# A change to a kernel

A Trainium2 kernel in Tile. Each change is traced through the code before it is run; then its result is given, and at the end why.

## The inputs

From the reference program:

~~~python
D_MODEL = 1024
BATCH = 1
SEQ = 256
DEPTH = 2
GRID_W = 64
CTX_LEN = 256
HEAD_DIM = 64
ROPE_THETA = 10000.0
EPS = 1e-6
N_SUB = 3
N_MOD = 3 * N_SUB
D_FF = 2816
S5_WIDTH = D_MODEL // 2
S5_GROUP = 16
S5_GROUPS = S5_WIDTH // S5_GROUP
S5_STATE = 64
S5_MIN_STEP = 1e-3
S5_MAX_STEP = 1e-1
GA_HEADS = (D_MODEL // 2) // HEAD_DIM
GA_KV = GA_HEADS // 4
AB_IN = S5_WIDTH + (GA_HEADS + 2 * GA_KV) * HEAD_DIM
Q_BLOCK = 128
WIN_HEADS = D_MODEL // HEAD_DIM
WIN_KV = WIN_HEADS // 4
WINDOW = 128
WIN_BLOCK = 128
WIN_IN = (WIN_HEADS + 2 * WIN_KV) * HEAD_DIM
N_EVEN = (DEPTH + 1) // 2
N_ODD = DEPTH // 2
kernel_name = 'hybrid_s5_gqa_swa_macaron_dit'
_drawn_inputs = setup_inputs
def setup_inputs(seed: int = 0) -> dict:
    key = jax.random.key(seed)
    ks = iter(jax.random.split(key, 32))
    f32 = jnp.float32
    def nrm(shape, scale):
        return scale * jax.random.normal(next(ks), shape, f32)
    d = D_MODEL
    g, p, hh = S5_GROUPS, S5_STATE, S5_GROUP
    return {
        'x': nrm((BATCH, SEQ, d), 1.0),
        'c': nrm((BATCH, d), 1.0),
        'ctx': nrm((BATCH, CTX_LEN, d), 1.0),
        'c_ctx': nrm((d,), 1.0),
        'mod_w': nrm((DEPTH, d, N_MOD * d), 0.5 * d ** -0.5),
        'mod_b': nrm((DEPTH, N_MOD * d), 0.01),
        'norm_g': 1.0 + nrm((DEPTH, N_SUB, d), 0.02),
        'ffn_wg': nrm((DEPTH, 2, d, D_FF), d ** -0.5),
        'ffn_wu': nrm((DEPTH, 2, d, D_FF), d ** -0.5),
        'ffn_wd': nrm((DEPTH, 2, D_FF, d), D_FF ** -0.5),
        'w_out': nrm((DEPTH, d, d), d ** -0.5),
        'qk_norm': 1.0 + nrm((DEPTH, 2, HEAD_DIM), 0.02),
        'ab_w_in': nrm((N_EVEN, d, AB_IN), d ** -0.5),
        's5_lam_re': -0.5 + nrm((N_EVEN, 2, g, p), 0.01),
        's5_lam_im': jnp.pi * jnp.arange(p, dtype=f32) + nrm((N_EVEN, 2, g, p), 0.01),
        's5_b_re': nrm((N_EVEN, 2, g, p, hh), (2 * hh) ** -0.5),
        's5_b_im': nrm((N_EVEN, 2, g, p, hh), (2 * hh) ** -0.5),
        's5_c_re': nrm((N_EVEN, 2, g, hh, p), p ** -0.5),
        's5_c_im': nrm((N_EVEN, 2, g, hh, p), p ** -0.5),
        's5_log_step': jax.random.uniform(next(ks), (N_EVEN, 2, g), f32,
                                          math.log(S5_MIN_STEP), math.log(S5_MAX_STEP)),
        's5_d': nrm((N_EVEN, S5_WIDTH), 1.0),
        's5_glu_w': nrm((N_EVEN, 2, S5_WIDTH, S5_WIDTH), S5_WIDTH ** -0.5),
        'win_w_in': nrm((N_ODD, d, WIN_IN), d ** -0.5),
        'win_sink': nrm((N_ODD, WIN_HEADS), 0.5),
    }
def setup_inputs(seed=0):
    import zlib
    import numpy as np
    out = dict(_drawn_inputs(seed))
    spreads = {}
    factors = {'mod_b': 5.682,
     'norm_g': 8.0,
     'qk_norm': 8.0,
     's5_lam_re': 64.0,
     's5_lam_im': 37.736,
     's5_b_re': 51.808,
     's5_b_im': 53.976,
     's5_c_re': 53.112,
     's5_c_im': 55.536,
     's5_log_step': 42.336,
     'win_sink': 8.0}
    for name, (base, spread) in spreads.items():
        noise = np.random.default_rng([zlib.crc32(name.encode()), seed]).standard_normal(out[name].shape)
        drawn = base * np.exp(spread * noise) if base else spread * noise
        out[name] = jnp.asarray(drawn.astype(out[name].dtype))
    for name, factor in factors.items():
        out[name] = (out[name] * factor).astype(out[name].dtype)
    return out
~~~

## The kernel

This version passes the check below. Parts that the changes do not touch are left out, as marked.

~~~python
import math
from contextlib import ExitStack
import numpy as np
import concourse.bass as bass
import concourse.tile as tile
from concourse import mybir
from concourse._compat import with_exitstack
from concourse.masks import make_identity
F32 = mybir.dt.float32
F32R = mybir.dt.float32r
BF16 = mybir.dt.bfloat16
AF = mybir.ActivationFunctionType
# ... lines 13 to 17 left out
KT = D // 128
# ... lines 19 to 22 left out
CTX, LAT = 0, 1
SPAN = [slice(0, 256), slice(256, 512)]
NEG = -1e30
def raw_ap(t, offset, pattern):
    return bass.AP(tensor=t.tensor, offset=t.offset + offset, ap=[list(p) for p in pattern])
@with_exitstack
def hybrid_kernel(ctx: ExitStack, tc: tile.TileContext, x, c, ctx_in, c_ctx, mod_w, mod_b, norm_g, ffn_wg, ffn_wu,
# ... lines 30 to 32 left out
    V, S, G, T = nc.vector, nc.scalar, nc.gpsimd, nc.tensor
    dbg = dbg or {}
    def pool(name, bufs=1, **kw):
        return ctx.enter_context(tc.tile_pool(name=name, bufs=bufs, **kw))
# ... lines 37 to 43 left out
    LOG = (6,)
    LOG = [(("wkv", 1), ("wq", 0, 0), ("wq", 0, 1), ("wq", 1, 0), ("wq", 1, 1), ("wo1", 0), ("wo1", 1))[i] for i in LOG]
# ... lines 46 to 56 left out
    TLS = (3, 3)
    SF = (1, 1)
    SO = 1
    MA = 2
    MW = 2
# ... lines 62 to 68 stand in the diff
    WX = 1
    WS = 2
    PG = 1
    ST = (1, 1)
    WK0 = 7
    RM = {(0,2):1,(1,0):1,(2,0):1,(2,2):1,(3,2):1,(4,0):1}
    FL = (1, 3)
    SPL = (1, 1, 1, 1)
    LT = 0
    GT = 3
# ... lines 79 to 85 stand in the diff
    const = pool("const")
# ... lines 87 to 92 stand in the diff
    def ps(name, tag="mm", shape=(128, 512)):
# ... lines 94 to 99 stand in the diff
    V.memset(ones, 1.0)
    mhalf = const.tile([128, 1], F32, name="mhalf")
    V.memset(mhalf, -0.5)
    small = {}
    def small_loads():
# ... lines 105 to 119 left out
    for s_ in range(2):
# ... lines 121 to 126 left out
    def small_cols():
# ... lines 128 to 130 left out
        S.activation(silc[:, :, 0:2], colsA[:, 0:16].rearrange("p (s k) -> p k s", s=2), AF.Silu)
# ... lines 132 to 137 left out
    class Operand:
        def __init__(self, name):
            self.name, self.t = name, [None, None]
            for half in range(2):
                self.renew(half)
        def renew(self, half, dtype=F32R):
            n = "%s%d" % (self.name, half)
            self.t[half] = hpool.tile([128, 2, 4, 256], dtype, name=n, tag=n)
            return self.t[half]
        def __getitem__(self, ix):
            return self.t[ix[2] // 4][ix[:2] + (ix[2] % 4,) + ix[3:]]
    hh, hl = Operand("hh"), Operand("hl")
    def both(p):
        return p.rearrange("p (a b) -> p a b", a=2)
    def tokens(t):
        return t // 2, slice((t % 2) * 128, (t % 2 + 1) * 128)
    bg = []
    lo_q = []
    def tick(hold=False):
        for _ in range(1):
            if not hold:
                flush()
            for _ in range(lo_rate[0]):
                if lo_q:
                    lo_q.pop(0)[1]()
            for g in list(bg):
                if next(g, "end") == "end":
                    bg.remove(g)
    lo_rate = [2]
# ... lines 167 to 174 left out
        for _ in g:
            n += 1
        if g in bg:
            bg.remove(g)
    def split(dst_hi, dst_lo, src, eng=None):
# ... lines 180 to 185 stand in the diff
    def fetch():
        while st["fetched"] < len(plan) and st["fetched"] < st["released"] + RB:
            i = st["fetched"]
            kind, key, a, b, srcs = plan[i]
            raw = ring.tile([128, 2048], F32, name="raw", tag="raw", bufs=RB)
            rv = raw[:, 0:a * b].rearrange("p (a b) -> p a b", a=a)
            for dst, src in srcs(rv):
                nc.sync.dma_start(dst, src)
            raws[i] = rv
            st["fetched"] += 1
    def prep(upto):
        while st["prepped"] <= upto and st["prepped"] < st["fetched"]:
            i = st["prepped"]
            kind, key, a, b, srcs = plan[i]
# ... lines 200 to 220 stand in the diff
        while lo_q and lo_q[0][0] <= i:
            lo_q.pop(0)[1]()
    def run_mods(n=None):
        while st["cur"] < len(plan) and plan[st["cur"]][0] == "m" and n != 0:
            n = None if n is None else n - 1
            i = st["cur"]
            fetch()
            mod_chunk(plan[i][1], raws.pop(i))
            st["cur"] += 1
            st["released"] += 1
            fetch()
    def ahead():
        i = st["cur"]
        while i < len(plan) and plan[i][0] != "w":
            i += 1
        prep(i)
    def use_raw(key):
        fetch()
        i = next(i for i in raws if plan[i][1] == key)
        return raws.pop(i)
    def done_raw():
        st["released"] += 1
        fetch()
    def use(key, pre=True, mods=True):
        if mods:
            run_mods()
        while plan[st["cur"]][0] == "s":
            st["cur"] += 1
        i = st["cur"]
        assert plan[i][1] == key, (plan[i][1], key)
        fetch()
        prep(i)
        lo_done(i)
        st["cur"] += 1
        if pre:
            ahead()
        return prepped.pop(i)
    def w_spec(key, w, r0, nr, c0, ncol):
        plan.append(("w", key, nr, ncol, lambda rv: [
# ... lines 260 to 266 left out
    def spread(specs, mods):
# ... lines 268 to 270 left out
        for i, sp in enumerate(specs):
# ... lines 272 to 349 left out
    def mod_gen(l, js, alloc, width):
# ... lines 351 to 353 left out
        raw, ma = {}, {}
# ... lines 355 to 362 left out
        for i, (j, c0, k) in enumerate(items):
            load(i + ahead_)
            for s_ in streams[j]:
                if s_ == streams[j][0] or (k % 2 and width == 1024):
                    yield
                if k == 0:
                    ma[c0, s_] = alloc("ma", c0 * 2 + s_)
                    V.tensor_scalar(ma[c0, s_], raw[i], silc[:, k, s_:s_ + 1], None, op0=OP.mult)
                else:
                    V.scalar_tensor_tensor(ma[c0, s_], raw[i], silc[:, k, s_:s_ + 1], ma[c0, s_], op0=OP.mult, op1=OP.add)
            raw.pop(i)
            if k == KT - 1 and c0 == n - 1:
# ... lines 375 to 377 left out
                for s_ in streams[j]:
                    for g in range(4):
                        c1, o = divmod(g * 256, width)
                        T.matmul(pm[32 * g:32 * g + 32, 0:256], one2[:, s_], ma[c1, s_][:, o:o + 256],
                                 start=s_ == streams[j][0], stop=s_ == LAT, tile_position=(0, 32 * g))
# ... lines 383 to 386 left out
    def sq_part(d, s_):
        late = sq_late.setdefault(s_, [])
        if d == 0:
            acc[s_] = tt("acc%d" % s_, [128, 256], bufs=1)
            S.activation(acc[s_], xT[:, d, SPAN[s_]], AF.Square)
# ... lines 392 to 395 left out
        S.activation(sq, xT[:, d, SPAN[s_]], AF.Square)
        late.append(sq)
    def norm_gen(l, s, s_, wait=NW, lag=1):
# ... lines 399 to 402 left out
        for t in range(2):
            for i, a in enumerate(parts):
# ... lines 405 to 408 left out
        G.tensor_tensor(rr, rs, mhalf.to_broadcast([128, 2]), op=OP.pow)
# ... lines 410 to 415 left out
        for i in range(KT + lag):
            if i < KT:
                assert (l, 3 * s, i) in mod_done and (l, 3 * s + 1, i) in mod_done
                h[i] = tt("h", [128, 256], tag="hh2", bufs=3)
                V.scalar_tensor_tensor(h[i], xT[:, i, sl], m[:, l, 3 * s + 1, i, s_:s_ + 1], pn[:, 0:256],
                                       op0=OP.mult, op1=OP.mult)
                if lag == 0:
                    yield
            k = i - lag
            if k >= 0:
                b = m[:, l, 3 * s, k, s_:s_ + 1]
                S.activation(hh[:, s_, k], h[k], AF.Identity, bias=b)
                if k % 2 == 0 or lag == 0:
                    V.scalar_tensor_tensor(hl[:, s_, k], h[k], b, hh[:, s_, k].bitcast(F32), op0=OP.add, op1=OP.subtract)
                else:
                    G.tensor_add(h[k], h[k], b.to_broadcast([128, 256]))
                    G.tensor_sub(hl[:, s_, k], h[k], hh[:, s_, k].bitcast(F32))
                yield k
    class Norm:
        def __init__(self, l, s, streams=(CTX, LAT), wait=NW, lag=1):
            self.k = {s_: -1 for s_ in streams}
            self.g = {s_: self.run(l, s, s_, (wait[0] + (len(streams) == 2 and wait[0] > 0 and s_ == LAT), wait[1]), lag)
                      for s_ in streams}
        def run(self, l, s, s_, wait, lag):
            for k in norm_gen(l, s, s_, wait, lag):
# ... lines 441 to 449 stand in the diff
            while self.k[s_] < k:
                next(self.g[s_])
            if k == KT - 1 and self.g[s_] in bg:
                bg.remove(self.g[s_])
        def need_both(self, k):
            for s_ in (CTX, LAT):
                next(self.g[s_])
            for s_ in (CTX, LAT):
                self.need(s_, k)
    def residual(d, psrc, l, j, s_):
        if (l, j, d) not in mod_done:
            flush()
        assert (l, j, d) in mod_done
        sl = SPAN[s_]
        V.scalar_tensor_tensor(xT[:, d, sl], psrc, m[:, l, j, d, s_:s_ + 1], xT[:, d, sl], op0=OP.mult, op1=OP.add)
    def hidden_post(hid, pg, pu, w):
        sg = tt("sg", [128, 512], tag="full", bufs=3)[:, 0:w]
        S.activation(sg, pg, AF.Silu)
# ... lines 468 to 475 left out
    def ffn(l, i, nm, hid, nxt, whole=False):
        mj = 2 if i == 0 else 8
        halves = (None,) if whole else (CTX, LAT)
        for f0, n in FG:
            hidden = []
            for fp in range(f0 // 2, (f0 + n) // 2):
                pss = [ps("pu") for _ in range(4)]
                fsl = [slice(0, 128), slice(128, 256)]
                if fp == 0:
                    if whole:
                        if not SO:
                            run_mods(1)
                        for e in ST:
                            lo_q.pop(0)[1]((V, G)[e])
                        flush()
                        nm.need_both(0)
                        ahead()
                        nm.need_both(1)
                        lo_done(st["cur"])
# ... lines 495 to 498 left out
                    for k, z in steps if whole else ():
                        for s_ in (CTX, LAT):
                            nm.need(s_, k)
# ... lines 502 to 518 left out
                    for hi_ in () if whole else halves:
                        for zs in ((0, 1), (2, 3)):
                            if cu is None and zs[0] == 2:
                                cu = use(("u", l, i, fp), pre=False)
                            for k in range(KT):
                                nm.need(hi_, k)
                                for z in zs:
                                    w = cg if z < 2 else cu
                                    mm3(pss[z][:, SPAN[hi_]], (w[0][:, k, fsl[z % 2]], w[1][:, k, fsl[z % 2]]),
                                        (hh[:, hi_, k], hl[:, hi_, k]), k == 0, k == KT - 1)
                                if hi_ == CTX and zs[0] == 0 and k in FK:
# ... lines 530 to 532 left out
                            if hi_ == 1 and zs[0] == 0:
                                ahead()
                    if not whole:
                        rests = [hidden_post(hid, pss[z], pss[2 + z], 512) for z in range(2)]
                else:
                    rests = []
                    for half, key in enumerate("gu"):
                        w = use((key, l, i, fp))
                        for f in range(2):
                            z = half * 2 + f
                            for k in range(KT):
                                mm3(both(pss[z]), (w[0][:, k, fsl[f]], w[1][:, k, fsl[f]]), (hh[:, :, k], hl[:, :, k]),
# ... lines 545 to 553 left out
            if f0 < 18:
                for dp in range(4):
                    cd = use(("d", l, i, f0, dp))
                    pds = [ps("pd") for _ in range(2)]
                    def part(e, f):
                        es = slice(e * 128, (e + 1) * 128)
                        mm3(pds[e], (cd[0][:, f, es], cd[1][:, f, es]), hidden[f], f == 0, f == n - 1)
                    for e in range(2):
                        for f in range(n - 1 if dp == 0 else n):
                            part(e, f)
                        if dp and e == 0:
                            for s_ in (CTX, LAT):
# ... lines 566 to 571 left out
                    for e in range(2) if dp == 0 else (1,):
                        for s_ in (CTX, LAT):
                            residual(dp * 2 + e, pds[e][:, SPAN[s_]], l, mj, s_)
                    calm_tick()
            else:
# ... lines 577 to 582 stand in the diff
                def part(s_, d, fs):
                    cd = cds[d // 4]
                    es = slice((d % 4) * 128, (d % 4 + 1) * 128)
                    if (s_, d) not in pds:
                        pds[s_, d] = ps("pd")
                    for f in fs:
                        mm3(pds[s_, d][:, 0:256], (cd[0][:, f, es], cd[1][:, f, es]),
                            (hidden[f][0][:, SPAN[s_]], hidden[f][1][:, SPAN[s_]]), f == 0, f == n - 1)
                for d in range(LD):
                    part(CTX, d, range(n - 1))
                for o, (s_, d) in enumerate(order):
# ... lines 594 to 604 stand in the diff
                return nx
    def ffn_last(l, i, nm, hid, gB, xo):
        NP = DFF // 256
        accs = []
        def down(fp, hd):
# ... lines 610 to 612 left out
            order = [(f, t, slice(hf * 512, hf * 512 + 512)) for f in range(2) for t in range(2) for hf in range(2)]
            if fp == NP - 1:
                order = [(f, t, hs) for t in range(2) for hs in (slice(0, 512), slice(512, 1024)) for f in range(2)]
            for f, t, hs in order:
                tl = slice(t * 128, (t + 1) * 128)
# ... lines 618 to 626 left out
        for fp in range(NP):
# ... lines 628 to 630 left out
            fsl = [slice(0, 128), slice(128, 256)]
            if fp == 0:
                for half, key in enumerate("gu"):
                    w = use((key, l, i, fp))
                    for k in range(KT):
                        nm.need(LAT, k)
                        for f in range(2):
                            mm3(pu[f][:, half], (w[0][:, k, fsl[f]], w[1][:, k, fsl[f]]),
                                (hh[:, LAT, k], hl[:, LAT, k]), k == 0, k == KT - 1)
# ... lines 640 to 645 left out
            else:
                for half, key in enumerate("gu"):
                    w = use((key, l, i, fp))
                    for f in range(2):
                        for k in range(KT):
                            mm3(pu[f][:, half], (w[0][:, k, fsl[f]], w[1][:, k, fsl[f]]),
                                (hh[:, LAT, k], hl[:, LAT, k]), k == 0, k == KT - 1)
# ... lines 653 to 657 left out
            if prev is not None:
# ... lines 659 to 665 left out
    def attn_loads():
        nc.gpsimd.dma_start(gains, raw_ap(qk_norm, 0, [[0, 128], [1, 256]]).rearrange("p (l z d) -> p l z d", l=2, z=2))
        nc.gpsimd.dma_start(sinkb[:, 0], raw_ap(win_sink, 0, [[0, 128], [1, 16]]))
        nc.gpsimd.dma_start(rp, rope.rearrange("(t p) z -> p t z", p=128))
    def rope_tables(l):
        for z in range(2):
            for hf in range(2):
                hs = slice(hf * 32, hf * 32 + 32)
                ho = slice(32 - hf * 32, 64 - hf * 32)
# ... lines 675 to 677 left out
    masks = const.tile([128, 3, 128], BF16, name="masks")
    sinkb = const.tile([128, 2, 16], F32, name="sinkb")
    def win_masks():
# ... lines 681 to 686 left out
        G.tensor_copy(masks[:, 0:2], mf)
        G.tensor_copy(masks[:, 2], ident)
        G.tensor_scalar(sinkb[:, 1], sinkb[:, 0], -1.0, None, op0=OP.mult)
    scr = const.tile([128, 1], F32, name="scr")
    def warm(f):
        S.activation(scr, ones, f)
    def rope_from(psrc, nh, l, z, t, eng=V):
# ... lines 694 to 697 left out
        for h in range(nh):
            S.activation(sq[:, h * 64:(h + 1) * 64], pv[:, h], AF.Square, accum_out=ss[:, h:h + 1])
        y = tt("hy", [128, 512], tag="h", bufs=2)[:, 0:w].rearrange("p (h d) -> p h d", d=64)
        if t is None:
            V.tensor_mul(y, pv, gains[:, l, z, None, :].to_broadcast([128, nh, 64]))
        else:
            t2 = tt("ht2", [128, 512], tag="full", bufs=3)[:, 0:w].rearrange("p (h d) -> p h d", d=64)
            for hf in range(2):
                hs = slice(hf * 32, hf * 32 + 32)
                ho = slice(32 - hf * 32, 64 - hf * 32)
                V.tensor_mul(t2[:, :, hs], pv[:, :, ho], ropeS[:, z, None, t, hs].to_broadcast([128, nh, 32]))
            V.tensor_mul(y, pv, ropeC[:, z, None, t, :].to_broadcast([128, nh, 64]))
            eng.tensor_add(y, y, t2)
        return y, ss[:, 0:nh]
    ready = set()
    def q_gen(ap, psrc, l, t, qT, h0, tok, rq, lag=1, eng=V, wait=1, ce=V):
        y, ss = rope_from(psrc, 8, l, 0, t, eng)
        for _ in range(wait):
            yield
        G.tensor_scalar(ss, ss, 64.0 / HD, 64.0 * EPS, op0=OP.mult, op1=OP.add)
        G.tensor_tensor(rq[:, 0], ss, mhalf.to_broadcast([128, 8]), op=OP.pow)
# ... lines 719 to 725 stand in the diff
            yield
        for i0 in (0, 4):
            pt = ps("pqt", "tp")
            for i in range(4):
                T.transpose(pt[:, i * 128:(i + 1) * 128],
                            hls[i0 // 4][:, i].rearrange("p a d -> p (a d)").bitcast(F32), ident)
            S.copy(qT[:, h0 + i0:h0 + i0 + 4, tok], pt.rearrange("p (h q) -> p h q", h=4))
        ready.add(("q", l, h0, tok.start))
    def k_gen(ap, psrc, nh, l, t, kTh, kTl, tok, lag=(1, 1)):
        y, ss = rope_from(psrc, nh, l, 1, t)
        G.tensor_scalar(ss, ss, 1.0 / HD, EPS, op0=OP.mult, op1=OP.add)
        r = tt("hr", [128, nh])
        G.tensor_tensor(r, ss, mhalf.to_broadcast([128, nh]), op=OP.pow)
        for _ in range(lag[0]):
            yield
# ... lines 741 to 747 stand in the diff
            hls.append(hl)
        for _ in range(lag[1]):
            yield
        for i0 in range(0, nh, 2):
            pt = ps("pkt", "tp")
            for i in range(2):
                for z in range(2):
                    T.transpose(pt[:, (z * 2 + i) * 128:(z * 2 + i + 1) * 128],
                                hls[i0 // 2][:, i, 2 * z:2 * z + 2].rearrange("p a d -> p (a d)").bitcast(F32), ident)
# ... lines 757 to 763 stand in the diff
        def scores(u, kvl):
            qcol, kvp, hg0, nkb, msk = units[u]
            nk = nkb * 128
            kv = kvp * 2 + kvl
            l = 0 if sinkb is None else 1
            assert ("q", l, (kv * 4 + hg0) // 8 * 8, qcol.start) in ready
            assert all(("k", l, b * 128) in ready for b in range(nkb))
            scs = []
            mx = tt("mx", [128, 8], bufs=3)
            for i in range(2):
                h = kv * 4 + hg0 + i
                sc = ps("sc")
                T.matmul(sc[:, 0:nk], qT[:, h, qcol], kTh[:, kv, 0:nk], start=True, stop=False)
                if msk is not None:
                    T.matmul(sc[:, msk[1] * 128:(msk[1] + 1) * 128], mask[:, 2], mask[:, msk[0]], start=False, stop=False)
                T.matmul(sc[:, 0:nk], qT[:, h, qcol], kTl[:, kv, 0:nk], start=False, stop=True)
# ... lines 780 to 782 left out
        def softmax(u, kvl, prev):
            if (u, kvl) in state:
                qcol, kvp, hg0, nkb, msk = units[u]
                nk = nkb * 128
                scs, mx, _ = state[u, kvl]
                hs = slice((kvp * 2 + kvl) * 4 + hg0, (kvp * 2 + kvl) * 4 + hg0 + 2)
                rqu = rq[:, qcol.start // 128]
                V.tensor_mul(mx[:, 2:4], mx[:, 0:2], rqu[:, 1, hs])
                if sinkb is not None:
                    V.tensor_tensor(mx[:, 2:4], mx[:, 2:4], sinkb[:, 1, hs], op=OP.min)
                    G.tensor_add(mx[:, 4:6], mx[:, 2:4], sinkb[:, 0, hs])
# ... lines 794 to 800 stand in the diff
                    P.append(p)
                if sinkb is not None:
                    S.activation(sm[:, 2:4], mx[:, 4:6], AF.Exp)
                state[u, kvl] = [P, sm]
            if prev in state:
                P, sm = state[prev]
                nk = units[prev[0]][3] * 128
                if sinkb is not None:
                    V.tensor_add(sm[:, 0:2], sm[:, 0:2], sm[:, 2:4])
                V.reciprocal(sm[:, 4:6], sm[:, 0:2])
                for i in range(2):
                    if sinkb is None and i == 0:
                        S.activation(P[i][:, 0:nk], P[i][:, 0:nk], AF.Copy, scale=sm[:, 4:5])
                        continue
                    (G if i else V).tensor_scalar(P[i][:, 0:nk], P[i][:, 0:nk], sm[:, 4 + i:5 + i], None, op0=OP.mult)
        def transposes(u, kvl):
            P, sm = state[u, kvl]
            nkb = units[u][3]
            pts = pt_slots[pt_n[0] % len(pt_slots)]
            pt_n[0] += 1
            for i in range(2):
                pt = ps("ppt", "tp")
                for kb in range(nkb):
                    T.transpose(pt[:, kb * 128:(kb + 1) * 128], P[i][:, kb * 128:(kb + 1) * 128], ident)
                S.copy(pts[:, 0:nkb, i * 128:(i + 1) * 128], pt[:, 0:nkb * 128].rearrange("p (b q) -> p b q", b=nkb))
            state[u, kvl] = pts
        def values(u):
            qcol, kvp, hg0, nkb, msk = units[u]
# ... lines 829 to 834 left out
            for i in range(2):
                hi, lo = dst(u, i)
                V.tensor_copy(hi, po[:, i * 128:(i + 1) * 128])
                V.tensor_sub(lo, po[:, i * 128:(i + 1) * 128], hi.bitcast(F32))
        n = len(subs)
        l = 0 if sinkb is None else 1
        TL, dp, sf = TLS[l], DP[l], SF[l]
        for s_ in range(n + TL):
# ... lines 843 to 857 left out
    tab_d = dram.tile([2, 128, 2, 1024], F32, name="tab_d")
    tp_d = dram.tile([240, 512], F32, name="tp_d")
    u_d = dram.tile([512, 512], F32, name="u_d")
    def me_ap(blk, z):
# ... lines 862 to 869 stand in the diff
            t2, e2 = t if t2 is None else t2, e2 or e
            e.tensor_mul(orr, ar, br)
            e.tensor_mul(t, ai, bi)
            e.tensor_sub(orr, orr, t)
# ... lines 874 to 878 left out
        def out_dma(dst, src):
            late.append((dst, src))
# ... lines 881 to 883 left out
        rowsP = pt_("rowsP", [32, 3, 128], tag="ats", bufs=2)
        rowsS = pt_("rowsS", [64, 3, 128], tag="Et0")
        lsP = pt_("lsP", [32, 2])
        lsS = pt_("lsS", [64, 1])
        for i, src in enumerate((lam_re, lam_im)):
            dma(rowsP[:, i, :], src[0].rearrange("r (q a) p -> (r q) (a p)", a=2))
            for z in range(2):
                dma(rowsS[:, i, 64 * z:64 * z + 64], src[0].rearrange("r g p -> (r g) p"))
# ... lines 892 to 910 left out
        lam = pt_("lam", [128, 3, 96], tag="ks1")
# ... lines 912 to 916 left out
        s0 = pt_("s0", [128, 5, 96], tag="CT0")
        s1 = pt_("s1", [128, 5, 96], tag="CT1")
# ... lines 919 to 922 left out
        G.tensor_tensor(er, ee.to_broadcast(W), xr, op=OP.pow)
# ... lines 924 to 951 left out
        S.activation(sh, th, AF.Sin, scale=0.5)
# ... lines 953 to 955 left out
        V.tensor_scalar(cs, sh, 1.0, None, op0=OP.add)
# ... lines 957 to 1000 left out
        for i in range(5):
            if i % 2:
                yield
            nxt = [pt_("us%d%d" % (i, z), U32) for z in range(2)]
# ... lines 1005 to 1046 left out
        st = slice(32, 96)
# ... lines 1048 to 1059 left out
        for r in range(2):
# ... lines 1061 to 1084 left out
            for blk in range(8 + LAG):
# ... lines 1086 to 1108 left out
                if blk >= LAG:
# ... lines 1110 to 1116 left out
                    ats = pt_("ats", [128, 512], bufs=2)
# ... lines 1118 to 1215 left out
    def mixer_ab(nm, ap, nxt):
# ... lines 1217 to 1220 left out
        for s_ in (CTX, LAT):
# ... lines 1222 to 1263 left out
        def s5t(name, bufs=1):
# ... lines 1265 to 1313 left out
                s5["py"][qd] = ps("py", "ms")
# ... lines 1315 to 1339 left out
        def gelu(qp, jh):
# ... lines 1341 to 1348 left out
            hi, lo = (z.t[0][:, jh, 2 * qp:2 * qp + 2] for z in (hh, hl))
# ... lines 1350 to 1373 left out
        for ch, t in enumerate(MX):
            at_tick(t, mod_raw, ch)
        at_tick(AH, ahead)
# ... lines 1377 to 1390 left out
        kTh = ap.tile([128, 2, 512], F32R, name="kTh")
        kTl = ap.tile([128, 2, 512], F32R, name="kTl")
        v = ap.tile([128, 4, 128], F32, name="v")
        qT = ap.tile([128, 8, 512], F32R, name="qT", tag="big")
        ckv = use(("abkv",))
        for t in range(4):
            tk = slice(t * 128, (t + 1) * 128)
            pkv = ps("pkv")
            for k in range(KT):
                s_, tl = tokens(t)
                mm3(pkv[:, 0:256], (hh[:, s_, k, tl], hl[:, s_, k, tl]), (ckv[0][:, k], ckv[1][:, k]), k == 0, k == KT - 1)
            S.copy(v[:, t], pkv[:, 128:256])
            bg.append(k_gen(ap, pkv[:, 0:128], 2, 0, t - 2 if t >= 2 else None, kTh, kTl, tk))
# ... lines 1404 to 1408 left out
        rq = ap.tile([128, 4, 2, 8], F32, name="rq")
        cqs = {}
        for t in range(4):
            s_, tl = tokens(t)
            pq = ps("pq")
            for i in range(2):
# ... lines 1415 to 1417 left out
                for k in range(4):
                    kk = i * 4 + k
                    mm3(pq, (hh[:, s_, kk, tl], hl[:, s_, kk, tl]), (cq[0][:, k], cq[1][:, k]), kk == 0, kk == KT - 1)
                if i:
                    bg.insert(bg.index(sg_), q_gen(ap, pq, 0, t - 2 if t >= 2 else None, qT, 0, slice(t * 128, (t + 1) * 128), rq[:, t], QL[t]))
                tick()
        tick()
# ... lines 1425 to 1431 stand in the diff
        def wo(pd, cw, c0, k, s_, first, last):
            mm3(both(pd) if s_ is None else pd, [w[:, k % 4, c0:c0 + 128] for w in cw],
                [cat(z, slice(None) if s_ is None else s_, k) for z in range(2)], first, last)
        wA = use(("wo0", 1, 0))
# ... lines 1436 to 1442 left out
        for c2 in range(2):
            pz = [ps("pz", "tp" if z < 2 else "ms") for z in range(4)]
            for z in range(2):
                if c2 and z == 1:
                    ahead()
                for k in range(4):
                    if c2 and z and k == 2:
                        lo_done(len(plan))
                    for e in range(2):
                        fs = slice((c2 * 2 + e) * 128, (c2 * 2 + e + 1) * 128)
                        mm3(both(pz[e * 2 + z]), (cw[z][0][:, k, fs], cw[z][1][:, k, fs]), (hh[:, :, k], hl[:, :, k]),
                            k == 0, k == 3)
                tick()
            for e in range(2):
                ct = c2 * 2 + e
                sg = tt("sgm", [128, 512], tag="full", bufs=3)
                S.activation(sg, pz[e * 2 + 1], AF.Sigmoid)
# ... lines 1460 to 1466 left out
        for ks in ((0, 1), (2, 3)):
            for d in range(4):
                for k in ks:
                    wo(pds[d], wB, d * 128, k, None, False, k == 3)
                if ks[0]:
                    for s_ in (CTX, LAT):
                        residual(d, pds[d][:, SPAN[s_]], 0, 5, s_)
                        sq_part(d, s_)
# ... lines 1475 to 1480 stand in the diff
            tick()
        for s_ in (CTX, LAT):
            pl = []
            for d in range(4, KT):
                pl.append(ps("pwo")[:, 0:256])
# ... lines 1486 to 1499 stand in the diff
        w = win_w_in[0]
        for i in range(2):
            w_spec(("wkv", i), w, 512 * i, 4, 1024, 512)
        for hf in range(2):
            for i in range(2):
                w_spec(("wq", hf, i), w, 512 * i, 4, hf * 512, 512)
        for dp in range(4):
            def srcs(rv, cs_=slice(dp * 256, (dp + 1) * 256)):
# ... lines 1508 to 1515 left out
    def mixer_win(nm, ap, nxt):
        kTh = ap.tile([128, 4, 512], F32R, name="kTh1")
        kTl = ap.tile([128, 4, 512], F32R, name="kTl1")
        v = ap.tile([128, 4, 256], F32, name="v1")
        qT = ap.tile([128, 16, 256], F32R, name="qT1")
        rq = ap.tile([128, 2, 2, 16], F32, name="rq1")
        ckv = [use(("wkv", 0), pre=MW == 0 or WA == 0)]
        pk = [ps("pkv1") for _ in range(4)]
        for s_ in (CTX, LAT):
            for kk in range(KT):
                nm.need(s_, kk)
                if kk == 4 and s_ == CTX:
                    ckv.append(use(("wkv", 1), pre=False))
                for t in (0, 1) if s_ == CTX else (2, 3):
                    tl = tokens(t)[1]
                    mm3(pk[t], (hh[:, s_, kk, tl], hl[:, s_, kk, tl]), (ckv[kk // 4][0][:, kk % 4], ckv[kk // 4][1][:, kk % 4]),
                        kk == 0, kk == KT - 1)
                if s_ == CTX and kk in WK:
                    run_mods(1)
                if s_ == CTX and kk == WA:
                    ahead()
                if s_ == LAT and kk == 3:
                    ahead()
                tick()
            for t in (0, 1) if s_ == CTX else (2, 3):
                S.copy(v[:, t], pk[t][:, 256:512])
                bg.append(k_gen(ap, pk[t][:, 0:256], 4, 1, t - 2 if t >= 2 else None, kTh, kTl,
                                slice(t * 128, (t + 1) * 128), KL[s_]))
        for hf in range(2):
            pq = [ps("pq1") for _ in range(2)]
            for i in range(2):
                cq = use(("wq", hf, i))
                for t in range(2):
                    tl = tokens(t)[1]
                    for k in range(4):
                        kk = i * 4 + k
                        mm3(pq[t], (hh[:, LAT, kk, tl], hl[:, LAT, kk, tl]), (cq[0][:, k], cq[1][:, k]), kk == 0, kk == KT - 1)
                    if i == 1:
                        bg.append(q_gen(ap, pq[t], 1, t, qT, hf * 8, slice(t * 128, (t + 1) * 128),
                                        rq[:, t, :, hf * 8:hf * 8 + 8], KL[2 + hf][t],
                                        (V, G)[QE[hf * 2 + t]], SPL[hf * 2 + t],
                                        (V, None)[QC[hf * 2 + t]]))
                    if not (LT and hf and i and t):
                        tick()
        if WX:
            warm(AF.Exp)
        units = [(slice(qt * 128, (qt + 1) * 128), kvp, hg0, 4, (0, 3) if qt == 0 else (1, 2))
# ... lines 1563 to 1569 stand in the diff
            for e in range(2):
                d = dp * 2 + e
                pd = ps("pwo1")
                for k in range(KT):
                    mm3(pd[:, 0:256], (cw[0][:, k, fsl[e]], cw[1][:, k, fsl[e]]), (hh[:, LAT, k], hl[:, LAT, k]), k == 0, k == KT - 1)
                residual(d, pd[:, 0:256], 1, 5, LAT)
                sq_part(d, LAT)
# ... lines 1577 to 1585 left out
        nm = nxt()
        xo_part(0)
        next(nm.g[LAT])
        prep(st["cur"] + 1)
        xo_part(1)
        nm.need(LAT, KT - 1)
# ... lines 1592 to 1605 left out
    for l, i, j in ((0, 1, 8), (1, 0, None)):
        for n, sp in enumerate(ffn_specs(l, i)):
# ... lines 1608 to 1620 left out
    for t in range(4):
        xnat.append(ring.tile([128, 2048], F32, name="xnat", tag="whi" if t < 2 else "wlo", bufs=2))
# ... lines 1623 to 1626 left out
    for s_ in (CTX, LAT):
# ... lines 1628 to 1644 left out
    with tc.tile_pool(name="hid", bufs=1) as hid, tc.tile_pool(name="prep", bufs=1) as pp:
        nm = Norm(0, 0, wait=(0, 1), lag=0)
# ... lines 1647 to 1655 left out
        def nxt():
# ... lines 1657 to 1663 left out
    with tc.tile_pool(name="mix0", bufs=1) as ap:
        nm = mixer_ab(nm, ap, Norm(0, 2))
    dump("x1")
    with tc.tile_pool(name="hid2", bufs=1) as hid:
        def nxt(s_, tables=None):
# ... lines 1669 to 1676 left out
    with tc.tile_pool(name="mix1", bufs=1) as ap:
        nm, pxs = mixer_win(nm, ap, lambda: Norm(1, 2, (LAT,), wait=(0, 1)))
    dump("x4")
    with tc.tile_pool(name="hid3", bufs=1) as hid:
# ... lines 1681 to 1716 left out
    for i, (shape, dtype) in enumerate(_OUTS):
# ... lines 1718 to 1722 left out
~~~

## The check

Each version is built for the chip and then run in the instruction-level simulator with its race detector on. The run must end, and the outputs must be finite and agree with the reference within bounds. A version can fail by a data race, a semaphore race, a deadlock, NaN or inf, wrong values, a read of memory that it has not written, or a refusal by the build. The simulator fills memory that was never written with NaN and refuses most reads of bytes that still belong to an earlier tile. Tile gives a tile its slot at its first write; tiles of one tag take their slots in the order in which the code first writes them, while other ready work may be reordered; a deadlock over slots is found when the kernel is built.

## Change 1, to the kernel above

~~~diff
--- before.py
+++ after.py
@@ -62,7 +62,7 @@
     AB1 = 6
     WA = 2
     IL = 0
-    NW = (1, 1)
+    NW = (0, 2)
     LD = 3
     KC = 0
     QC = (0, 1, 0, 0)
@@ -79,7 +79,6 @@
     GN = 1
     AH = 26
     KL = ((3, 7), (1, 2), (2, 3), (1, 1))
-    PB = (8, 6)
     TBB = 3
     SB = 1
     ctx.enter_context(tc.manual_schedule())
@@ -87,6 +86,7 @@
     resid = pool("resid")
     hpool = pool("hpool")
     ring = pool("ring")
+    xw = pool("xw")
     tmp = pool("tmp")
     psum = pool("psum", space=PSUM)
     dram = pool("dram", space=DRAM)
@@ -94,6 +94,11 @@
         return psum.tile(list(shape), F32, name=name, tag=tag, bufs={"mm": 4, "tp": 2, "ms": 2}[tag])
     def tt(name, shape, tag=None, bufs=2, dtype=F32):
         return tmp.tile(list(shape), dtype, name=name, tag=tag or name, bufs=bufs)
+    xn = [0]
+    def xt_(name, shape, dtype=F32, i=None):
+        if i is None:
+            i = xn[0] = (xn[0] + 1) % 8
+        return xw.tile(list(shape), dtype, name=name, tag="x%d" % i)
     ident = const.tile([128, 128], F32, name="ident")
     make_identity(nc, ident)
     ones = const.tile([128, 1], F32, name="ones")
@@ -180,6 +185,7 @@
         (S.copy if eng is None else eng.tensor_copy)(dst_hi, src)
         V.tensor_sub(dst_lo, src, dst_hi.bitcast(F32))
     RB = 3
+    FIRST = (("abu", 0), ("g", 0, 1, 0), ("g", 1, 0, 0), ("wkv", 0), ("g", 1, 1, 0))
     plan = []
     st = {"cur": 0, "fetched": 0, "released": 0, "prepped": 0}
     raws, prepped = {}, {}
@@ -200,21 +206,35 @@
             if kind != "w":
                 st["prepped"] += 1
                 continue
-            hi = ring.tile([128, 2048], F32R, name="whi", tag="whi", bufs=2)
-            lo = ring.tile([128, 2048], F32R, name="wlo", tag="wlo", bufs=2)
             n = a * b
             raw = raws.pop(i)
-            v = [t[:, 0:n].rearrange("p (a b) -> p a b", a=a) for t in (hi, lo)]
-            np_ = 4 if lo_rate[0] == 1 else 2
-            for j in range(np_):
-                js = slice(j * a // np_, (j + 1) * a // np_)
-                S.copy(v[0][:, js], raw[:, js])
-                lo_q.append((i, lambda eng=G if key in LOG else V, js=js, v=v, raw=raw, a=a: lo_part(js, v, raw, a, eng)))
+            if key in FIRST:
+                assert n == 2048
+                np_ = 4
+                v = [Pieces(z, a, b) for z in ("fhi", "flo")]
+                pieces = list(zip(v[0].t, v[1].t))
+            else:
+                hi = ring.tile([128, 2048], F32R, name="whi", tag="whi", bufs=2)
+                lo = ring.tile([128, 2048], F32R, name="wlo", tag="wlo", bufs=2)
+                v = [t[:, 0:n].rearrange("p (a b) -> p a b", a=a) for t in (hi, lo)]
+                np_ = 4 if lo_rate[0] == 1 else 2
+                pieces = [[t[:, j * a // np_:(j + 1) * a // np_] for t in v] for j in range(np_)]
+            for j, (ph, pl_) in enumerate(pieces):
+                src = raw[:, j * a // np_:(j + 1) * a // np_]
+                S.copy(ph, src)
+                lo_q.append((i, lambda eng=G if key in LOG else V, ph=ph, pl_=pl_, src=src, last=j == np_ - 1:
+                             lo_part(ph, pl_, src, last, eng)))
             prepped[i] = v
             st["prepped"] += 1
-    def lo_part(js, v, raw, a, eng):
-        eng.tensor_sub(v[1][:, js], raw[:, js], v[0][:, js].bitcast(F32))
-        if js.stop == a:
+    class Pieces:
+        def __init__(self, name, a, b):
+            self.n = a // 4
+            self.t = [xt_(name, [128, a // 4, b], F32R, 2 * j + (name == "flo")) for j in range(4)]
+        def __getitem__(self, ix):
+            return self.t[ix[1] // self.n][(ix[0], ix[1] % self.n) + ix[2:]]
+    def lo_part(ph, pl_, src, last, eng):
+        eng.tensor_sub(pl_, src, ph.bitcast(F32))
+        if last:
             st["released"] += 1
             fetch()
     def lo_done(i):
@@ -441,9 +461,6 @@
                 if k is not None:
                     self.k[s_] = k
                 yield
-        def push(self, s_):
-            if 0 <= self.k[s_] < KT - 1:
-                self.need(s_, self.k[s_] + 1)
         def start(self, s_):
             bg.append(self.g[s_])
         def need(self, s_, k):
@@ -577,6 +594,7 @@
                 cds = [use(("d", l, i, f0, dp), pre=dp == 0) for dp in range(2)]
                 nx = nxt()
                 lo_rate[0] = 1
+                ahead()
                 order = [(s_, d) for hf in range(2) for s_ in (CTX, LAT) for d in range(4 * hf, 4 * hf + 4)] if IL else \
                     [(s_, d) for s_ in (CTX, LAT) for d in range(KT)]
                 pds = {}
@@ -594,11 +612,9 @@
                     part(s_, d, (n - 1,) if o < LD else range(n))
                     residual(d, pds.pop((s_, d))[:, 0:256], l, mj, s_)
                     sq_part(d, s_)
-                    if s_ == LAT and d == 3:
-                        ahead()
+                    if s_ == LAT and d == 5:
+                        prep(st["cur"] + 1)
                     tick()
-                    if s_ == LAT:
-                        nx.push(CTX)
                     if d == KT - 1:
                         nx.start(s_)
                 lo_rate[0] = 2
@@ -719,7 +735,7 @@
         G.tensor_scalar(rq[:, 1], rq[:, 0], -1.0, None, op0=OP.mult)
         hls = []
         for i0 in (0, 4):
-            hl = ap.tile([128, 4, 2, 64], F32R, name="qhl", tag="qhl", bufs=2 if l == 0 else 4)
+            hl = ap.tile([128, 4, 2, 64], F32R, name="qhl", tag="qhl", bufs=2) if l == 0 else xt_("qhl", [128, 4, 2, 64], F32R)
             split(hl[:, :, 0], hl[:, :, 1], y[:, i0:i0 + 4], ce)
             hls.append(hl)
         for _ in range(lag):
@@ -741,7 +757,7 @@
         V.tensor_mul(y, y, r[:, :, None].to_broadcast([128, nh, 64]))
         hls = []
         for i0 in range(0, nh, 2):
-            hl = ap.tile([128, 2, 4, 64], F32R, name="khl", tag="P", bufs=PB[l])
+            hl = ap.tile([128, 2, 4, 64], F32R, name="khl", tag="khl", bufs=3) if l else xt_("khl", [128, 2, 4, 64], F32R)
             yy = y[:, i0:i0 + 2, None, :].to_broadcast([128, 2, 2, 64])
             (S.copy if KC & 1 + l else V.tensor_copy)(hl[:, :, 0:2], yy)
             V.tensor_sub(hl[:, :, 2:4], yy, hl[:, :, 0:2].bitcast(F32))
@@ -757,7 +773,7 @@
             S.copy(kTh[:, i0:i0 + 2, tok], pt[:, 0:256].rearrange("p (h q) -> p h q", h=2))
             S.copy(kTl[:, i0:i0 + 2, tok], pt[:, 256:512].rearrange("p (h q) -> p h q", h=2))
         ready.add(("k", l, tok.start))
-    def attention(ap, units, qT, rq, kTh, kTl, v, dst, pt_slots, mask=None, sinkb=None, pbufs=4):
+    def attention(ap, units, qT, rq, kTh, kTl, v, dst, pt_slots, mask=None, sinkb=None):
         subs = [(u, kvl) for u in range(len(units)) for kvl in range(2)]
         state = {}
         pt_n = [0]
@@ -794,7 +810,7 @@
                 sm = tt("smx", [128, 8], bufs=3)
                 P = []
                 for i in range(2):
-                    p = ap.tile([128, 512], F32, name="P", tag="P", bufs=pbufs)
+                    p = xt_("P", [128, 512])
                     S.activation(p[:, 0:nk], scs[i][:, 0:nk], AF.Exp, bias=mx[:, 2 + i:3 + i],
                                  scale=rqu[:, 0, hs.start + i:hs.start + i + 1],
                                  accum_out=sm[:, i:i + 1])
@@ -862,8 +878,16 @@
         return me_d[blk // 2][:, blk % 2].rearrange("p e b z n -> p (e b) z n")[:, :, z, :]
     rho8 = const.tile([128, 32], F32, name="rho8")
     def s5_prep(pp):
+        xi = {"CT0": 0, "CT1": 1, "ks0": 2, "ks1": 3, "Et0": 4, "Et1": 5}
+        na = [0]
         def pt_(name, shape, tag=None, bufs=1):
-            return pp.tile(list(shape), F32, name=name, tag=tag or name, bufs=bufs)
+            tag = tag or name
+            if tag == "ats":
+                na[0] += 1
+                return xt_(name, shape, F32, 6 + na[0] % 2)
+            if tag in xi:
+                return xt_(name, shape, F32, xi[tag])
+            return pp.tile(list(shape), F32, name=name, tag=tag, bufs=bufs)
         E = G
         def cmul(orr, oi, ar, ai, br, bi, t, e=None, t2=None, e2=None):
             e = e or E
@@ -1425,7 +1449,7 @@
         units = [(slice(qt * 128, (qt + 1) * 128), 0, hg0, 4 if qt >= 2 else 2, None) for qt in range(4) for hg0 in (0, 2)]
         attention(ap, units, qT, rq, kTh, kTl, v,
                   lambda u, i: tuple(z[:, u // 4, 4 + units[u][2] + i, tokens(u // 2)[1]] for z in (hh, hl)),
-                  [z[:, s_] for z in (hh.renew(0, F32), hl.renew(0, F32)) for s_ in (CTX, LAT)], pbufs=PB[0])
+                  [z[:, s_] for z in (hh.renew(0, F32), hl.renew(0, F32)) for s_ in (CTX, LAT)])
         gc = ap.tile([128, 2, 2, 4, 256], F32R, name="gc", tag="big")
         def cat(z, s_, k):
             return (hh, hl)[z][:, s_, k] if k >= 4 else gc[:, z, s_, k]
@@ -1475,6 +1499,7 @@
                 tick()
         wA = use(("wo0", 1, 1), pre=False)
         wB = use(("wo0", 0, 1), pre=False)
+        ahead()
         def finish(d, pd, s_):
             residual(d, pd, 0, 5, s_)
             sq_part(d, s_)
@@ -1486,14 +1511,12 @@
                 for k in range(4, 8):
                     wo(pl[-1], wA, (d - 4) * 128, k, s_, k == 4, False)
                 tick()
-            if s_ == LAT:
-                ahead()
             for d in range(4, KT):
                 for k in range(4):
                     wo(pl[d - 4], wB, (d - 4) * 128, k, s_, False, k == 3)
+                if s_ == LAT and d == 5:
+                    prep(st["cur"] + 1)
                 finish(d, pl[d - 4], s_)
-                if s_ == LAT:
-                    nxt.push(CTX)
             nxt.start(s_)
         return nxt
     def win_specs():
@@ -1563,7 +1586,7 @@
                  for kvp in range(2) for qt in range(2) for hg0 in (0, 2)]
         attention(ap, units, qT, rq, kTh, kTl, v,
                   lambda u, i: tuple(z[:, LAT, units[u][1] * 4 + units[u][2] + i, units[u][0]] for z in (hh, hl)),
-                  [ap.tile([128, 4, 256], F32, name="pts%d" % i) for i in range(4)], mask=masks, sinkb=sinkb, pbufs=PB[1])
+                  [ap.tile([128, 4, 256], F32, name="pts%d" % i) for i in range(4)], mask=masks, sinkb=sinkb)
         fsl = [slice(0, 128), slice(128, 256)]
         for dp in range(4):
             cw = use(("wo1", dp))
~~~

### Trace

1. Hunks in order.
- `NW` becomes `(0, 2)`, which changes how many times a norm generator yields before its work.
- `PB` goes. It had set 8 and 6 slots for tag `P`.
- Pool `xw` and `xt_` arrive: tags `x0`..`x7`, one slot each, chosen round robin or by index.
- `FIRST`, `Pieces` and the new `prep` put five weights into 4+4 tiles of tags `x0`..`x7` instead of `whi`/`wlo`. `lo_part` takes pieces.
- `push` goes, with its two printed calls.
- `ffn` calls `ahead()` right after `nxt()`, and `prep(cur+1)` at LAT d=5.
- `qhl` moves to `x` tags in layer 1.
- `khl` moves to `x` tags in layer 0, and to its own tag with `bufs=3` in layer 1.
- `P` moves to `x` tags. `pbufs` goes.
- Six `s5_prep` tags and `ats` map onto `x0`..`x7`.
- `mixer_ab` calls `ahead()` after `wB`, and `prep(cur+1)` at LAT d=5.

2. Is `Pieces` indexed correctly? A gate weight has a=8, b=256, so n=2. `w[0][:, k, fsl]` gives `t[k//2][:, k%2, fsl]`; k=0 is tile 0 row 0, k=3 is tile 1 row 1, k=7 is tile 3 row 1. For `("wkv", 0)`, a=4, b=512 and n=1, so `[:, kk % 4]` gives tile kk row 0, of 512 columns. The source rows `raw[:, j*a//4:(j+1)*a//4]` match. The uses of `abu` are left out.

3. Is each low part written from bytes already written? `S.copy(ph, src)` precedes the queued `eng.tensor_sub(pl_, src, ph.bitcast(F32))`. The defaults bind `ph`, `pl_`, `src` and `last` per iteration. `last` is true for j=3 only, so `released` rises once per weight. `use` calls `lo_done(i)` before returning, so all eight pieces are written before a matmul. The operands are SBUF fp32 and stay legal.

4. Do sizes agree in one `x` slot? `Pieces`, `qhl`, layer 0 `khl` and `P` each have 512 fp32, 2 KiB. The printed `s5_prep` shapes are 480, 288, 384 and 512 elements or fewer. Eight slots make 16 KiB. Mix0 loses eight `P` slots, 16 KiB. Mix1 loses 6+4 slots and gains three, a net 2 KiB more with `xw`. The pool total cannot be formed from the printed lines.

5. Can a `FIRST` weight hold the `x` slots while another `x` tile must be written? In `mixer_ab`, `ahead()` comes after `attention`, so every `P` there has its reads emitted already. Its `prep(cur+1)` comes after the last LAT matmuls of `wA`, which are in the loop above. At the end of `ffn(0,0)`, `abu` needs `s5_prep` to have finished; whether `nxt()` drains it is left out. In `mixer_win`, `wkv0` is read until LAT kk=3, and `qhl` is first written after both streams. That fits.

6. Layer 1 `qhl` and `P`: four `q_gen` calls write eight tiles, and each sub writes two `P`. The last `q_gen` has wait 1 and lag 1, so its transposes should come within about three ticks, while a `P` reaches its slot only after six other `P` tiles. The attention loop's ticks are left out, but the margin looks sufficient.

7. Layer 1 `khl` now has `bufs=3`. How many are live? `nh` is 4, so each `k_gen` writes two tiles in `for i0 in range(0, nh, 2)` and transposes them only after `for _ in range(lag[1]): yield`. For CTX, `KL[0]` is `(3, 7)`, and two generators (t=0, t=1) are appended after the CTX loop. Count ticks from LAT kk=0.
- Ticks 1 to 3: both generators take their three `lag[0]` yields.
- Tick 4 (kk=3): t=0 writes A0 and A1. In the same tick t=1 writes B0 (third slot), then B1, the fourth tile.
- Ticks 4 to 10: the seven `lag[1]` yields.
- Tick 11: t=0 emits `T.transpose` of A0 and A1.

So B1 needs the slot of A0, whose readers come seven ticks later. The write is `V.tensor_copy`, since `KC` is 0, so VectorE stops there in program order.

8. Must TensorE have anything from VectorE after B1 before it can reach those transposes? Test what PE does between ticks 4 and 11.
- LAT `hh`/`hl`: that norm generator started at the end of `ffn`, has had the eight CTX ticks, and stands ahead in `bg`. With roughly two waiting yields it should be done by about LAT tick 4. It likely does not close a cycle.
- `wq(0,0)`: `ahead()` at LAT kk=3 preps it, and tick 4 pops its two low parts from `lo_q` before running `bg`. These precede B1.
- PSUM for `pq`: its two slots come from `pk[0]` and `pk[1]`, read by `rope_from` at tick 1. These precede B1.
- `wq(0,1)`: `use(("wq", 0, 0))` comes after tick 8, and its `ahead()` preps `wq(0,1)`. Its low parts are `V` subtractions, since `LOG` holds only `("wo1", 1)`, emitted at tick 9. They stand behind B1.

After tick 10, i=1 begins with `use(("wq", 0, 1))` and `mm3(pq[t], ..., (cq[0][:, k], cq[1][:, k]))` for t=0. Those matmuls read the low half. Only after them does tick 11 emit the transposes of A0.

9. The cycle: B1 on VectorE waits for A0's transposes; on TensorE they stand behind the `wq(0,1)` matmuls; those wait for its low parts; on VectorE these stand behind B1. The Trainium skill's PSUM page calls the VectorE queue strict FIFO and says matmuls start and complete in program order, so no engine overtakes.

10. Did the old count avoid this? With six slots A0 to B1 all fit. The LAT generators, `KL[1]` = `(1, 2)`, write C0, C1, D0 and D1 at tick 10, so the first to wait is D0. By then `wq(0,1)`'s low parts are out (tick 9), and TensorE reaches tick 11 unaided. So six escapes the cycle and three does not.

11. Could the scheduler lift other VectorE work over B1? The data dependencies alone hold no cycle, so reordering would free it. `tc.manual_schedule()` is called, which suggests the written order is kept; its body is not shown. This is the one uncertainty.

12. Weighing: indices, low parts and weight slots hold on the printed lines. `khl` at three slots closes a loop between VectorE and TensorE whenever the written order is kept, and it would show while slots are assigned at build. The hidden `s5_prep` drain and pool total are lesser risks. The forecast is a deadlock over slots.

Verdict before the run: it deadlocks (chance of passing: 30 in 100).

### Result

The version deadlocked.

~~~text
DeadlockException: Deadlock detected!
Tile khl_12299 (needed by I-12300, InstTensorCopy from kernel.py::762) is waiting for a slot of tag 'khl' (without tag= or offset=, a tile's tag is its name) of pool 'mix1' (bufs=3); all of that tag's slots are held by khl_12289, khl_12292, khl_12296.
Tile raw_12348 (needed by I-12349, InstDMACopy from kernel.py::199) is waiting for a slot of tag 'raw' (without tag= or offset=, a tile's tag is its name) of pool 'ring' (bufs=3); all of that tag's slots are held by raw_11860, raw_12132, raw_12286.
If the tiles on a line above must be live at the same time, raise bufs= for their tag or give some of them another tag.
  line 1742, in kernel: with tile.TileContext(nc) as tc:
~~~

## Trying a fix

Steps 7 to 9 hold: `khl_12299` is B1, and `khl_12289`, `khl_12292`, `khl_12296` are A0, A1, B0 in the three slots of `mix1`. `raw_12348` is a separate line of the message. Layer 1 needs four slots before tick 11; the `x` tags give eight without growing `mix1`.

~~~diff
--- before.py
+++ after.py
@@ -758,5 +758,5 @@
         hls = []
         for i0 in range(0, nh, 2):
-            hl = ap.tile([128, 2, 4, 64], F32R, name="khl", tag="khl", bufs=3) if l else xt_("khl", [128, 2, 4, 64], F32R)
+            hl = xt_("khl", [128, 2, 4, 64], F32R)
             yy = y[:, i0:i0 + 2, None, :].to_broadcast([128, 2, 2, 64])
             (S.copy if KC & 1 + l else V.tensor_copy)(hl[:, :, 0:2], yy)
~~~

A0 to D1 take all eight `x` slots, so no `khl` waits for another. At tick 4 they wait only for `wkv0`, whose last matmuls at LAT kk=3 are emitted before that tick. The first `qhl` comes at tick 12, after the transposes of tick 11. `mix1` loses 6 KiB. The risk is a further slot cycle among `qhl` and `P`, or in unprinted lines, but their order and round-robin position stay unchanged. Chance of passing: 76 in 100.

The patched version passed the check.

The run confirms that no slot cycle remains. The patch cures the fault: the eight layer 1 `khl` tiles find eight `x` slots. It gives up their own tag, so A0 to B1 must wait for the readers of `wkv0` and the first `qhl` tiles for the `khl` transposes. That those waits are harmless rested partly on left-out lines until the run.

## Why change 1 failed

The deciding rule is that the tiles of one tag are first written in the written order, and that a blocked write holds back the later work of its engine unless that work is lifted over it; the deadlock shows that under `manual_schedule` nothing was lifted over B1. The Trainium skill states strict FIFO for VectorE and program order for matmuls. Formerly the six `P` slots that `PB` gave layer 1 let B1 be written at once, and D0 was the first tile to wait, behind the low parts that TensorE needed.

On a chip. The build stops while the instructions are being ordered, so no program exists and nothing reaches a chip.

The trace in hindsight. Steps 7 to 9 decided it, and they hold. The result settles step 11's doubt: the written order was kept and nothing was lifted over B1. Step 8's claim on the LAT norm generator ("should be done by about LAT tick 4") was an estimate over left-out lines, and the cycle does not need it. Step 6's margin for `qhl` and `P`, and step 5's drain of `s5_prep`, rested on left-out lines too; the patched version keeps the lines of both, now with `khl` in the same slots, and passes the check. The runs showed no second fault.

To carry over. When a tag's `bufs` shrinks or tiles move to another tag, count the tiles written before the first is read for the last time, then check whether the engine doing the blocked write must still produce something that the reader's queue needs first, directly or through another engine.
